# A change to a kernel

A Trainium2 kernel in raw Bass. Each change is traced through the code before it is run; then its result is given, and at the end why.

## The inputs

From the reference program:

~~~python
D_MODEL = 1024
BATCH = 1
SEQ = 128
DEPTH = 1
DEC_BATCH = 1
DEC_SEQ = 512
PAST_LEN = 128
GRID_W = 64
EPS = 1e-6
HY_CH = 512
HY_SHORT = 3
HY_EMB = 33
HY_FILT_HID = 64
HY_MIN_DECAY = math.log(1e-2) / 1.5
HY_MAX_DECAY = math.log(1e-2) / 0.3
GLA_HEADS = 4
GLA_DK = 64
GLA_DV = 128
GLA_KEY = GLA_HEADS * GLA_DK
GLA_VAL = GLA_HEADS * GLA_DV
GLA_RANK = 16
GLA_GATE_NORM = 16.0
GLA_CHUNK = 64
MIX_W = HY_CH + GLA_VAL
IN_COLS = 3 * HY_CH + 2 * GLA_KEY + 2 * GLA_VAL + 2 * GLA_RANK
PEER_HEADS = 8
PEER_NKEYS = 128
PEER_EXPERTS = PEER_NKEYS * PEER_NKEYS
PEER_DQ = 256
PEER_TOPK = 16
PEER_BLOCK = 128
kernel_name = "hyena_gla_peer_diffusion_step"
~~~

The reference program's inputs, by name, type and shape:

~~~text
x_prompt: float32 [1, 128, 1024]
x_sample: float32 [1, 512, 1024]
state_gla: float32 [1, 1, 2, 4, 64, 128]
c: float32 [1, 1024]
c_ctx: float32 [1024]
w_ada: float32 [1, 1024, 6144]
b_ada: float32 [1, 6144]
norm_pre1: float32 [1, 1024]
norm_post1: float32 [1, 1024]
norm_pre2: float32 [1, 1024]
norm_post2: float32 [1, 1024]
w_in: float32 [1, 1024, 3104]
hy_conv_w: float32 [1, 3, 1536]
hy_conv_b: float32 [1, 1536]
hf_w1: float32 [1, 33, 64]
hf_b1: float32 [1, 64]
hf_w2: float32 [1, 64, 64]
hf_b2: float32 [1, 64]
hf_w3: float32 [1, 64, 1024]
hf_freq: float32 [1, 64]
hy_bias: float32 [1, 512]
gla_w2_f: float32 [1, 16, 256]
gla_b_f: float32 [1, 256]
gla_w2_b: float32 [1, 16, 256]
gla_b_b: float32 [1, 256]
gla_norm: float32 [1, 128]
w_out: float32 [1, 1024, 1024]
peer_wq: float32 [1, 1024, 2048]
peer_keys: float32 [1, 8, 2, 128, 128]
peer_u: float32 [1, 16384, 1024]
peer_v: float32 [1, 16384, 1024]
~~~

## The kernel

This version passes the check below. Parts that the changes do not touch are left out, as marked.

~~~python
import math
from contextlib import ExitStack
import numpy as np
import concourse.bass as bass
from concourse import mybir
ALU = mybir.AluOpType
ACT = mybir.ActivationFunctionType
AX_X = mybir.AxisListType.X
F32 = mybir.dt.float32
F32R = mybir.dt.float32r
U32 = mybir.dt.uint32
U16 = mybir.dt.uint16
BF16 = mybir.dt.bfloat16
P = 128
D = 1024
KD = D // P
LP, LS = 128, 512
T = LP + LS
TH = T // 2
NT = T // P
# ... lines 21 to 32 left out
PH, NKEYS, TOPK = 8, 128, 16
HP = 2 * PH
HK = PH * TOPK
NBLK = 128
# ... lines 37 to 47 left out
C_ALL = C_GB + 4
NADA = 12
# ... lines 50 to 56 stand in the diff
BLK_C = BLK_A + NTD * NB_B
RING = 8
R2 = 4
# ... lines 60 to 68 stand in the diff
MIX_ORDER = [("mix", 0), ("mix", 1), ("mix", 2), ("turn", 0), ("mix", 3), ("turn", 1), ("mix", 4), ("turn", 2),
             ("turn", 3), ("ada", 10), ("turn", 4), ("ada", 11)]
# ... lines 71 to 73 left out
def seq_of(tile):
    return 0 if tile == 0 else 1
# ... lines 76 to 82 stand in the diff
    with ctx:
        base = 16 * KiB + 256
        def at(name, kib, shape, dt=F32):
            return nc.alloc_sbuf_tensor_at(name, shape, dt, offset=int(base + kib * KiB))
        def sem(name):
            return ctx.enter_context(nc.semaphore(name))
# ... lines 89 to 125 left out
        mix_sb = at("mix_sb", 148, [P, NT, D])
        diag = at("diag", 168, [P, 2, 512])
        sq_scr = at("sq_scr", 172, [P, D])
        h2T = at("h2T", 128, [P, KD, T])
        scores = at("scores", 148, [P, NT, HP, NKEYS])
        keysT = at("keysT", 188, [P, HP, NKEYS])
# ... lines 132 to 138 stand in the diff
        cols_hk = at("cols_hk", 28, [P, 3, TD])
# ... lines 140 to 160 stand in the diff
        vlo = at("vlo", 187, [P, R2, D], F32R)
        vgat = at("vgat", 40, [P, GSLOT, D])
        y0 = at("y0", 56, [P, D])
        x1b = at("x1b", 60, [P, NT, D])
        yout = at("yout", 80, [P, NT, D])
# ... lines 166 to 171 left out
        ident = small("ident", [P, 128])
# ... lines 173 to 200 left out
        selw = at("selw", 188, [P, NT, 3, HK])
        work = at("work", 140, [P, 10, HK])
        itopf = at("itopf", 145, [P, HP, 16])
        ps = ctx.enter_context(nc.psum_tensor("ps", [P, 8, 512], F32))
        order = ["fa_p", "fa_s", "ada0", "fb_p", "fb_s", "ada1", "adc0", "ada2"]
# ... lines 206 to 220 left out
        order += [f"kv{c}{d}" for c, d in KV_ORDER]
        for c in range(NT):
            order += [f"at{c}0", f"at{c}1"] + {0: ["ada8"], 1: ["ada9"], 2: ["adc8"], 3: ["adc9"]}.get(c, [])
            order += [f"o{c - 1}"] if c else []
        order += [f"o{NT - 1}"]
        order += [f"gr0{s}{h}" for s in range(2) for h in range(2)]
# ... lines 227 to 233 stand in the diff
                order += [f"gr1{s}{h_}" for s in range(2) for h_ in range(2)]
            else:
                order += [f"sc{h-1}p", f"sc{h-1}s"]
        order += [f"sc{HP-1}p", f"sc{HP-1}s"]
        unit = {u: n for n, u in enumerate(order)}
# ... lines 239 to 241 left out
        def bank(u, a=0, b=512):
# ... lines 243 to 246 left out
        def wait_unit(eng, u):
            eng.wait_ge(bank_full, unit[u] + 1)
        def drain_of(u):
            return drained[unit[u] % 8]
        def wait_drained(eng, u):
            eng.wait_ge(drained[unit[u] % 8], unit[u] // 8 + 1)
# ... lines 253 to 307 left out
        h2lo_ready = sem("h2lo_ready")
# ... lines 309 to 319 left out
        def last_unit(l):
            kind, i = l
# ... lines 322 to 335 left out
        x1_stored = sem("x1_stored")
        ld_x1 = sem("ld_x1")
        idx_ready = sem("idx_ready")
        u_gathered = [sem(f"u_gathered{b}") for b in range(GSLOT)]
        v_gathered = [sem(f"v_gathered{b}") for b in range(GSLOT)]
        dot_done = sem("dot_done")
        dots_gelu = sem("dots_gelu")
        w0_ready = sem("w0_ready")
        y0_zero = sem("y0_zero")
        v_added = sem("v_added")
# ... lines 346 to 353 left out
        gelu_done = sem("gelu_done")
        topk_exp_in = sem("topk_exp_in")
        topk_exp = sem("topk_exp")
# ... lines 357 to 369 stand in the diff
        w_ready = sem("w_ready")
        whi_ready = sem("whi_ready")
        wlo_ready = sem("wlo_ready")
        y_ssq = sem("y_ssq")
        y_ms = sem("y_ms")
        y_rt = sem("y_rt")
# ... lines 376 to 383 stand in the diff
                body(it, False, *more)
        def y_bank(t):
# ... lines 386 to 388 left out
        def _(sp_):
# ... lines 390 to 399 left out
            def load_w(l):
                kind, i = l
# ... lines 402 to 441 left out
            sp_.dma_start(x_dram.rearrange("(t p) d -> p t d", p=P), x_sb[:]).then_inc(x1_stored, 16)
            load_w(loads[-1])
            def load_u(n, slot):
                sp_.dma_start(uraw[:, slot], u_t[bass.ds(n, 1)].rearrange("o p k e -> p (o k) e")
# ... lines 446 to 452 stand in the diff
                load_u(n, n)
            def step_a(it, first):
# ... lines 455 to 466 left out
            def step_b(it, first):
                for b in range(NB_B):
                    n = it * NB_B + b + BLK_A
                    store_a(n, b % 4)
                    sp_.wait_ge(uhi_ready, n + 1)
                    sp_.wait_ge(ulo_ready, n + 1)
                    load_u(n + 4, b % 4)
                    if b == 0 and not first:
                        store_g(it * 2 - 1, 1, 1)
                    elif b == HALF:
                        store_g(it * 2, 0, 1)
                    elif b % HALF == HALF - 1:
                        half = b // HALF
                        sp_.wait_ge(gate_staged, it * 32 + 16 * (half + 1))
                        store_g(it * 2 + half, half, 0)
            loop(sp_, NTD, step_b)
            store_g(NTD * 2 - 1, 1, 1)
            def load_2(n):
                b = n % R2
# ... lines 486 to 499 stand in the diff
                store_a(n, n % 4)
                if n + 4 < NBLK:
# ... lines 502 to 504 left out
                if n == BLK_C + 4:
                    for b in range(2):
                        sp_.wait_ge(g_stored[b], 32 * NTD)
                    for b in range(4):
                        sp_.wait_ge(a_stored[b], 16 * (BLK_C // 4))
# ... lines 510 to 512 left out
            for b in range(4):
                sp_.wait_ge(a_stored[b], 16 * (NBLK // 4))
# ... lines 515 to 519 left out
            sp_.wait_ge(h_full, NBLK)
# ... lines 521 to 526 left out
        def _(pe):
            def rows(t):
                return slice(t * P, (t + 1) * P)
            def transposes(u, pieces):
                wait_bank_free(pe, u)
                for j, a in enumerate(pieces):
                    last = pe.transpose(bank(u, j * P, (j + 1) * P), a, ident[:])
                last.then_inc(bank_full, 1)
            def both(up, us, m, pieces, wait=None):
                wait_bank_free(pe, up)
# ... lines 537 to 631 left out
            for c in range(CT):
                cc = slice(c * P, (c + 1) * P)
                up, us = f"yi{c}p", f"yi{c}s"
                wait_bank_free(pe, up)
                pe.matmul(bank(up, 0, LP), Yc[:, 0, cc], tabp[:, 2], start=True, stop=False)
                pe.matmul(bank(up, 0, LP), Yn[:, 0, cc], tabp[:, 3], start=False, stop=True).then_inc(bank_full, 1)
# ... lines 638 to 724 left out
            for kind, t in MIX_ORDER:
# ... lines 726 to 733 left out
                elif kind == "ada":
                    ada(t)
                else:
                    pe.wait_ge(xn2_ready, t + 1)
                    for h in range(2):
# ... lines 739 to 746 stand in the diff
                wait_drained(pe, f"q{h}s")
                wait_bank_free(pe, f"sc{h}p")
                pe.matmul(bank(f"sc{h}p", 0, NKEYS), qbuf[:, h % 2, 0:LP], keysT[:, h, :], start=True, stop=True
# ... lines 750 to 755 left out
            def three_parts(ua, ub, whi_, wlo_):
                wait_bank_free(pe, ua)
                wait_bank_free(pe, ub)
                for k in range(KD):
                    for j, (w, h) in enumerate(((whi_, h2hi), (whi_, h2lo), (wlo_, h2hi))):
                        st, en = k == 0 and j == 0, k == KD - 1 and j == 2
                        first = pe.matmul(bank(ua, 0, TH), w[:, k, :], h[:, k, 0:TH], start=st, stop=en)
                        last = pe.matmul(bank(ub, 0, TH), w[:, k, :], h[:, k, TH:T], start=st, stop=en)
                first.then_inc(bank_full, 1)
                last.then_inc(bank_full, 1)
            pe.wait_ge(h2lo_ready, NT)
# ... lines 767 to 775 left out
            for b in range(8):
                pe.wait_ge(drained[b], len([u for u in order if unit[u] % 8 == b]))
            def first_products(n, b, first, beside=None):
                pe.wait_ge(uhi_ready, n + 1)
                pe.wait_ge(ulo_ready, n + 1)
                if not (first and b < 4):
                    pe.wait_ge(gelu_done, n - 3)
# ... lines 783 to 789 stand in the diff
                    if beside:
                        beside(k)
            def step_a(it, first):
                for b in range(4):
                    first_products(it * 4 + b, b, first)
            def slots_to_rows(d):
                if d >= NTD:
                    return
                pe.wait_ge(sel_ready, d + 1)
                if d >= 2:
                    pe.wait_ge(cl_drained, d - 1)
                for j in range(3):
                    last = pe.transpose(ps[:, 6 + d % 2, j * P:(j + 1) * P], selw[:, 1 + d, j, :], ident[:])
                last.then_inc(cl_full, 1)
# ... lines 804 to 810 stand in the diff
                        tok = it * P + q
                        quad = q // 4
                        if q % 4 == 0 and not (first and quad < 4):
                            pe.wait_ge(gate_staged, it * 32 + quad - 3)
                        pe.wait_ge(onehot_ready, tok + 1)
                        if k == 0:
                            pe.wait_ge(onehot_j_ready, it * NB_B + b + 1)
# ... lines 818 to 824 stand in the diff
                pe.wait_ge(vhi_ready, n + 1)
                pe.wait_ge(whi_ready, n + 1)
                pe.wait_ge(vlo_ready, n + 1)
                pe.wait_ge(wlo_ready, n + 1)
# ... lines 829 to 834 left out
            def step_2(it, first):
                for b in range(R2):
                    second_ready(it * R2 + b)
                    for t in range(1, NT):
                        if first and b == 0 and t == 1:
                            pe.wait_ge(gate_staged, TD // 4)
                        if first and b == 0 and t == 3:
                            pe.wait_ge(gelu_done, NBLK)
                        last = second_products(b, t, first and b == 0, False)
                    last.then_inc(s2_used, 1)
# ... lines 845 to 854 left out
        def _(dve):
            chain = [0]
            def seq(ins):
                chain[0] += 1
                ins.then_inc(seq_dve, 1)
                dve.wait_ge(seq_dve, chain[0])
            def rsqrt_mean(row, n, width, ms, rt, parts=1):
# ... lines 862 to 864 left out
                dve.tensor_scalar(v, v, 1.0 / width, EPS, ALU.mult, ALU.add).then_inc(ms, 1)
# ... lines 866 to 873 left out
            for layer, (name, b) in enumerate((("fa", 0), ("fb", 1))):
                for s in "ps":
# ... lines 876 to 878 left out
                    dve.tensor_scalar(ft[:, 0, c0:c1], bank(u, 0, c1 - c0)[0:HID], hfc[:, b:b + 1], hfc[:, 2:3],
                                      ALU.add, ALU.mult).then_inc(drain_of(u), 1)
# ... lines 881 to 887 left out
            def modulation(i):
# ... lines 889 to 891 left out
                dve.tensor_tensor(mod[:, 4 * i:4 * i + 4, :], seq_pair,
                                  colv[:, C_BADA + 4 * i:C_BADA + 4 * i + 4].unsqueeze(2).broadcast_to([P, 4, 2]),
                                  ALU.add).then_inc(drain_of(u), 1)
# ... lines 895 to 898 left out
            for t in range(NT):
# ... lines 900 to 907 left out
                dve.tensor_tensor(km[:, t], ytmp[:, 0], ytmp[:, 1], ALU.subtract).then_inc(kpm_ready, 1)
# ... lines 909 to 1100 left out
            def rsqrt_of(v, ms, rt, n):
                dve.tensor_scalar(v, v, 1.0 / D, EPS, ALU.mult, ALU.add).then_inc(ms, 1)
                dve.wait_ge(rt, n)
                seq(dve.reciprocal(v, v))
            def mixed(t):
# ... lines 1106 to 1110 left out
                dve.tensor_tensor(x_sb[:, t], x_sb[:, t], mix_sb[:, t], ALU.add).then_inc(x1_ready, 1)
# ... lines 1112 to 1140 left out
            pos = work[:, 1].bitcast(U32)
            def best_experts(t):
                val4 = sval[:, t].rearrange("p (h w) k -> p h w k", w=2)
                seq(dve.tensor_copy(itopf[:], sidx[:, t]))
                off = 0
                for a0, na, nb in CAND:
                    last = dve.tensor_tensor(cand[:, :, off:off + na * nb].rearrange("p h (a b) -> p h a b", b=nb),
                                             val4[:, :, 0, a0:a0 + na].unsqueeze(3).broadcast_to([P, PH, na, nb]),
                                             val4[:, :, 1, 0:nb].unsqueeze(2).broadcast_to([P, PH, na, nb]), ALU.add)
                    off += na * nb
                seq(last)
                for h in range(PH):
                    c_ = cand[:, h]
                    b0, b1 = best[:, 16 * h:16 * h + 8], best[:, 16 * h + 8:16 * h + 16]
                    seq(dve.max(b0, c_))
                    seq(dve.match_replace(crep[:], b0, c_, NEG))
                    dve.max_index(pos[:, 16 * h:16 * h + 8], b0, c_)
                    seq(dve.max(b1, crep[:]))
                    seq(dve.max_index(pos[:, 16 * h + 8:16 * h + 16], b1, crep[:]))
                bv = best.rearrange("p (h k) -> p h k", k=TOPK)
                seq(dve.tensor_tensor(selw[:, t, 2].rearrange("p (h k) -> p h k", k=TOPK), bv,
                                      bv[:, :, 0:1].broadcast_to([P, PH, TOPK]), ALU.subtract))
                sh = [work[:, 2 + j].bitcast(U32) for j in range(4)]
                ra, rb, tmp = work[:, 6], work[:, 7], work[:, 8]
                for j in range(4):
                    last = dve.tensor_scalar(sh[j], pos, 4 - j, None, ALU.logical_shift_right)
                seq(last)
                seq(dve.scalar_tensor_tensor(ra, sh[1], -2.0, sh[0], ALU.add, ALU.max))
                seq(dve.scalar_tensor_tensor(ra, sh[2], -8.0, ra, ALU.add, ALU.max))
                seq(dve.scalar_tensor_tensor(ra, sh[3], -24.0, ra, ALU.add, ALU.max))
                seq(dve.tensor_scalar(rb, ra, 8.0, 16.0, ALU.mult, ALU.add))
                seq(dve.scalar_tensor_tensor(rb, ra, 16.0, rb, ALU.mult, ALU.min))
                for m, c in ((4.0, 32.0), (2.0, 48.0)):
                    seq(dve.tensor_scalar(tmp, ra, m, c, ALU.mult, ALU.add))
                    seq(dve.tensor_tensor(rb, rb, tmp, ALU.min))
                seq(dve.tensor_tensor(rb, pos, rb, ALU.subtract))
                i4 = itopf[:].rearrange("p (h w) k -> p h w k", w=2)
                for j, rank in enumerate((ra, rb)):
                    seq(dve.tensor_tensor(oneh[:], rank.unsqueeze(2).broadcast_to([P, HK, 16]),
                                          iota[:, 0:16].unsqueeze(1).broadcast_to([P, HK, 16]), ALU.is_equal))
                    o4 = oneh[:].rearrange("p (h k) a -> p h k a", k=TOPK)
                    seq(dve.tensor_tensor(o4, o4, i4[:, :, j, :].unsqueeze(2).broadcast_to([P, PH, TOPK, 16]), ALU.mult))
                    seq(dve.tensor_reduce(selw[:, t, j], oneh[:], AX_X, ALU.add))
            dve.wait_ge(h2lo_ready, NT)
            dve.wait_ge(stored, 16)
            for h in range(HP):
                up, us = f"sc{h}p", f"sc{h}s"
                wait_unit(dve, up)
                dve.tensor_copy(scores[:, 0, h], bank(up, 0, NKEYS)).then_inc(drain_of(up), 1)
                wait_unit(dve, us)
                dve.tensor_copy(scores[:, 1:NT, h], bank(us).rearrange("p (t n) -> p t n", n=NKEYS)).then_inc(drain_of(us), 1)
                wait_drained(dve, up)
                wait_drained(dve, us)
# ... lines 1194 to 1206 stand in the diff
            for t in range(NT):
                ev = selw[:, t, 2].rearrange("p (h k) -> p h k", k=TOPK)
                seq(dve.tensor_reduce(work[:, 2, 0:PH], ev, AX_X, ALU.add))
# ... lines 1210 to 1216 stand in the diff
            for d in range(NTD):
                dd = slice(d * P, (d + 1) * P)
                dve.wait_ge(cl_full, d + 1)
                c3 = cols_hk[:, 0:3, dd]
                dve.tensor_copy(c3, ps[:, 6 + d % 2, 0:3 * P].rearrange("p (j n) -> p j n", j=3)).then_inc(cl_drained, 1)
                dve.wait_ge(cl_drained, d + 1)
            dve.wait_ge(x1_stored, 16)
            dve.wait_ge(ulo_ready, BLK_A + 1)
            def split_u(n, b):
                dve.wait_ge(uhi_ready, n + 1)
# ... lines 1227 to 1246 stand in the diff
                        dve.wait_ge(onehot_used, q + 1 - RING)
                    dve.tensor_scalar(eA[:, q % RING], iota[:], cols_hk[:, 0, q:q + 1], cols_hk[:, 2, q:q + 1],
# ... lines 1249 to 1294 stand in the diff
                rsqrt_of(v, y_ms, y_rt, n + 1)
                y_ = y0[:] if t == 0 else ps[:, y_bank(t):y_bank(t) + 2, :].rearrange("p a e -> p (a e)")
                seq(dve.scalar_tensor_tensor(yout[:, t], y_, v, g2row[:, seq_of(t)], ALU.mult, ALU.mult))
                dve.tensor_tensor(yout[:, t], yout[:, t], x1b[:, t], ALU.add).then_inc(y_fin, 1)
# ... lines 1299 to 1302 left out
        def _(act):
            chain = [0]
            def seq(ins):
                chain[0] += 1
                ins.then_inc(seq_act, 1)
                act.wait_ge(seq_act, chain[0])
            def move(u, dst, src=None, func=ACT.Copy, **kw):
                wait_unit(act, u)
                act.activation(dst, bank(u) if src is None else src, func, **kw).then_inc(drain_of(u), 1)
# ... lines 1312 to 1397 left out
            def mixed(t):
                for h in range(2):
# ... lines 1400 to 1402 left out
                    act.activation(mix_sb[:, t, h * 512:(h + 1) * 512], bank(u), ACT.Copy).then_inc(drain_of(u), 1)
# ... lines 1404 to 1411 left out
            def turned(t):
                for h in range(2):
                    wait_drained(act, f"tr2_{t}{h}")
                act.activation(h2hi[:, :, t * P:(t + 1) * P], h2T[:, :, t * P:(t + 1) * P], ACT.Copy).then_inc(h2hi_ready, 1)
            for kind, t in MIX_ORDER:
                if kind == "ada":
                    mod_row(t)
# ... lines 1419 to 1425 stand in the diff
                    wait_w(act, l)
                if h >= 2:
                    wait_unit(act, f"q{h - 2}s")
                act.activation(qwhi[:, h % 2], wtile(l)[:, :, (h % 4) * P:(h % 4 + 1) * P], ACT.Copy).then_inc(qwhi_ready, 1)
            act.wait_ge(h2lo_ready, NT)
            split_q(0)
            for h in range(HP):
# ... lines 1433 to 1436 left out
                for a, s in enumerate("ps"):
                    u = f"q{h}{s}"
# ... lines 1439 to 1444 stand in the diff
                    act.wait_ge(h_full, n - 1)
                    act.wait_ge(ulo_ready, n - 1)
                act.activation(uhi[:, b % 2], uraw[:, b % 4], ACT.Copy).then_inc(uhi_ready, 1)
            def n_round(n, b):
                return (n - b % 4) * 4 + 16
            def gelu(n, b, first):
# ... lines 1451 to 1457 stand in the diff
                gelu(n, b, first)
            def stage(it, b, first):
                for quad in range(QB * b, QB * b + QB):
# ... lines 1461 to 1464 left out
                    act.activation(gst[:, half, :, off:off + 4], ps[:, 4 + quad % 4, :].rearrange("p (q i) -> p i q", q=4),
                                   ACT.Copy).then_inc(gate_staged, 1)
            def slot_keys(m):
                act.wait_ge(cl_drained, m // NB_B + 1)
                if m >= 2:
                    act.wait_ge(onehot_used, TB * (m - 1))
                for k in range(TB):
                    q = TB * m + k
# ... lines 1473 to 1483 stand in the diff
                for b in range(4):
                    pair(it * 4 + b, b, False, False)
            for n in range(BLK_A - 4, BLK_A):
                if n == BLK_A - 2:
                    act.wait_ge(topk_exp_in, 1)
                    act.activation(selw[:, :, 2], selw[:, :, 2], ACT.Exp).then_inc(topk_exp, 1)
# ... lines 1490 to 1531 stand in the diff
                else:
                    act.wait_ge(y_tile, t)
                y_ = y0[:] if t == 0 else ps[:, y_bank(t):y_bank(t) + 2, :].rearrange("p a e -> p (a e)")
                act.activation(junk[:], y_, ACT.Square, accum_out=stat[:, 0, t:t + 1]).then_inc(y_ssq, 1)
# ... lines 1536 to 1538 left out
        def _(pool):
# ... lines 1540 to 1547 left out
            for t in range(NT):
                tt = slice(t * P, (t + 1) * P)
                pool.wait_ge(h2hi_ready, t + 1)
                pool.tensor_tensor(h2lo[:, :, tt], h2T[:, :, tt], h2hi[:, :, tt].bitcast(F32), ALU.subtract).then_inc(h2lo_ready, 1)
            for h in range(HP):
# ... lines 1553 to 1556 left out
                pool.tensor_tensor(qwlo[:, h % 2], wtile(l)[:, :, (h % 4) * P:(h % 4 + 1) * P], qwhi[:, h % 2].bitcast(F32),
                                   ALU.subtract).then_inc(qwlo_ready, 1)
            def split_u(n, b, first):
                pool.wait_ge(uhi_ready, n + 1)
                if not (first and b < 2):
                    pool.wait_ge(h_full, n - 1)
                pool.tensor_tensor(ulo[:, b % 2], uraw[:, b % 4], uhi[:, b % 2].bitcast(F32), ALU.subtract).then_inc(ulo_ready, 1)
# ... lines 1564 to 1582 stand in the diff
                step_u(it, False)
            pool.wait_ge(x1_stored, 16)
            pool.wait_ge(idx_ready, 1)
            for k in range(GSLOT):
                gather_u(k)
# ... lines 1588 to 1597 stand in the diff
            for k in range(GSLOT, HK):
# ... lines 1599 to 1615 left out
    C, S = tables(LS)
    fwd = np.stack([C, S], 1).reshape(4, P, 2, LS).transpose(1, 0, 2, 3)
    inv = np.stack([C.T / LS, S.T / LS], 1).reshape(4, P, 2, LS).transpose(1, 0, 2, 3)
    C, S = tables(LP)
# ... lines 1620 to 1657 left out
        args.append(nc.dram_tensor(name, shape, F32, kind="ExternalOutput").ap())
# ... lines 1659 to 1665 left out
~~~

## The check

Each version is built for the chip and then run in the instruction-level simulator with its race detector on. The run must end, and the outputs must be finite and agree with the reference within bounds. A version can fail by a data race, a semaphore race, a deadlock, NaN or inf, wrong values, a read of memory that it has not written, or a refusal by the build. The simulator fills memory that was never written with NaN and refuses most reads of bytes that still belong to an earlier tile.

## Change 1, to the kernel above

~~~diff
--- before.py
+++ after.py
@@ -50,7 +50,9 @@
 ADA_1, ADA_2 = 4, 10
 TD = T - P
 NTD = TD // P
-BLK_A = 40
+TU = NT - 1
+TA = TD - P
+BLK_A = 52
 NB_B = 16
 QB = P // 4 // NB_B
 TB = 4 * QB
@@ -60,9 +62,31 @@
 GSLOT = 4
 THALF = P // 2
 NHALF = TD // THALF
+POOL_FROM = 24
+NDOT = 2 * HK
+U_LAST = 44
 DOTS_B = 2
-DOTS_IT = DOTS_B * NB_B
-POOL_FROM = 8
+DOTS_C = 3
+GELU_U = U_LAST + 1
+TURN_U = U_LAST + 2
+def dots_before(n):
+    m = n - BLK_A
+    if m <= U_LAST:
+        return -(-HK * m // (U_LAST + 1))
+    if n <= BLK_C:
+        return HK + DOTS_B * (m - U_LAST - 1)
+    d = dots_before(BLK_C)
+    if n <= NBLK:
+        return d + DOTS_C * (n - BLK_C)
+    return min(NDOT, d + DOTS_C * (NBLK - BLK_C) + 3 * (n - NBLK) // 2)
+def dots_at(n):
+    return range(dots_before(n), dots_before(n + 1))
+GELU_P = next(n for n in range(NBLK) if dots_before(NBLK + n) == NDOT) + 1
+V_FROM = GELU_P + 2
+def values_before(n):
+    return max(0, -(-HK * (n - V_FROM) // (NBLK - V_FROM)))
+def values_at(n):
+    return range(values_before(n), values_before(n + 1))
 T_EARLY = 4
 CAND = [(0, 2, 16), (2, 2, 8), (4, 4, 4), (8, 8, 2)]
 NCAND = sum(na * nb for _, na, nb in CAND)
@@ -76,7 +100,7 @@
 def bass_hybrid_layer(nc, x, cvec, w_ada, w_in, w_out, w_q, cols, hfcols, hf_w1, hf_w2, hf_w3,
                       gla_w2, gnorm, state, keys_t, u_t, u_rows, v_tab, zfeat, decay, tab_fwd, tab_inv, tab_p,
                       masks, ident_d, iota_d, out, out_state):
-    a_dram = nc.dram_tensor("gelu_scratch", [NBLK, P, TD], F32, kind="Internal").ap()
+    a_dram = nc.dram_tensor("gelu_scratch", [P, NBLK, TA], F32, kind="Internal").ap()
     g_dram = nc.dram_tensor("gate_scratch", [NHALF, P, NBLK, THALF], F32, kind="Internal").ap()
     x_dram = nc.dram_tensor("residual_scratch", [T, D], F32, kind="Internal").ap()
     ctx = ExitStack()
@@ -132,7 +156,7 @@
         qbuf = at("qbuf", 28, [P, 2, T])
         qwhi = at("qwhi", 128, [P, 2, KD, 128], F32R)
         qwlo = at("qwlo", 136, [P, 2, KD, 128], F32R)
-        srep = at("srep", 147.5, [P, NKEYS])
+        srep = at("srep", 201, [P, NKEYS])
         crep = at("crep", 128, [P, NCAND])
         cand = at("cand", 129, [P, PH, NCAND])
         oneh = at("oneh", 132, [P, HK, 16])
@@ -140,21 +164,20 @@
         uraw = at("uraw", 80, [P, 4, KD, 128])
         uhi = at("uhi", 96, [P, 2, KD, 128], F32R)
         ulo = at("ulo", 104, [P, 2, KD, 128], F32R)
-        aout = at("aout", 112, [P, 4, TD])
+        aout = at("aout", 112, [P, 4, TA])
         eA = at("eA", 122, [P, RING, 128])
         eB = at("eB", 126, [P, 2, TB, 128])
         gst = at("gst", 139, [P, 2, 128, 64])
         ugat = at("ugat", 0, [P, GSLOT, D])
-        junk = at("junk", 16, [P, D])
-        h2row = at("h2row", 36, [P, D])
-        idx0 = at("idx0", 120, [P, HK], U32)
-        dots = at("dots", 120.5, [P, DOTS_IT])
-        acur = at("acur", 120.625, [P, DOTS_IT])
-        w0 = at("w0", 121, [P, HK])
-        gate0 = at("gate0", 121.5, [P, HK])
-        vraw = at("vraw", 122, [P, 4, D])
-        ain = at("ain", 139, [P, 4, TD])
-        gin = [at(f"gin{b}", k, [P, NHALF, R2, THALF]) for b, k in enumerate((147, 112))]
+        junk = at("junk", 134, [P, D])
+        h2row = [at("h2row_u", 36, [P, D]), at("h2row_p", 16, [P, D])]
+        h2turn = at("h2turn", 144, [P, D])
+        idxs = at("idxs", 118, [P, 2, HK], U32)
+        dots = at("dots", 119, [P, 2, HK])
+        gate_s = at("gate_s", 120, [P, 2, HK])
+        vraw = [at(f"vraw{b}", k, [P, D]) for b, k in enumerate((122, 126, 130, 28))]
+        ain = [at(f"ain{b}", k, [P, R2, TA]) for b, k in enumerate((139, 96))]
+        gin = [at(f"gin{b}", k, [P, NHALF, R2, THALF]) for b, k in enumerate((147, 104))]
         whi = at("whi", 155, [P, R2, TD], F32R)
         wlo = at("wlo", 163, [P, R2, TD], F32R)
         vhi = at("vhi", 171, [P, R2, D], F32R)
@@ -227,7 +250,7 @@
         order += [f"ot{c}" for c in range(NT)]
         for kind, t in MIX_ORDER:
             order += {"mix": [f"mx0{t}", f"mx1{t}"], "turn": [f"tr2_{t}0", f"tr2_{t}1"], "ada": [f"ada{t}"]}[kind]
-        order += ["adc10", "adc11", "hr0", "hr1"]
+        order += ["adc10", "adc11"] + [f"h{x}{h}" for x in "up" for h in range(2)]
         for h in range(HP):
             order += [f"q{h}p", f"q{h}s"]
             if h == 0:
@@ -357,13 +380,15 @@
         sel_ready = sem("sel_ready")
         cl_full = sem("cl_full")
         cl_drained = sem("cl_drained")
+        h2row_ready = sem("h2row_ready")
+        w_turned = sem("w_turned")
         onehot_ready = sem("onehot_ready")
         onehot_j_ready = sem("onehot_j_ready")
         onehot_used = sem("onehot_used")
         gate_full = sem("gate_full")
         gate_staged = sem("gate_staged")
         v_landed = [sem(f"v_landed{b}") for b in range(4)]
-        a_landed = [sem(f"a_landed{b}") for b in range(4)]
+        a_landed = [sem(f"a_landed{b}") for b in range(2)]
         g_landed = [sem(f"g_landed{b}") for b in range(2)]
         vhi_ready = sem("vhi_ready")
         vlo_ready = sem("vlo_ready")
@@ -376,8 +401,7 @@
         y_fin = sem("y_fin")
         stored = sem("stored")
         assert len(loads) % 3 == 0
-        assert BLK_A % 4 == 0 and BLK_C % 4 == 0 and BLK_C + 8 < NBLK and DOTS_IT * NTD == HK
-        IT_2 = NBLK // TOPK
+        assert BLK_A % 4 == 0 and BLK_C % 4 == 0 and BLK_C + 8 < NBLK and TURN_U + 1 == (NTD - 1) * NB_B - 1
         def loop(eng, n, body, *more):
             body(0, True, *more)
             with eng.Fori(1, n) as it:
@@ -446,7 +470,7 @@
                               ).then_inc(u_landed[slot], 16)
             def store_a(n, slot):
                 sp_.wait_ge(gelu_done, n + 1)
-                sp_.dma_start(a_dram[bass.ds(n, 1)].rearrange("o p t -> p (o t)"), aout[:, slot]
+                sp_.dma_start(a_dram[:, bass.ds(n, 1), :].rearrange("p o t -> p (o t)"), aout[:, slot]
                               ).then_inc(a_stored[slot], 16)
             wait_unit(sp_, last_unit(loads[-3]))
             for n in range(4):
@@ -486,14 +510,14 @@
                 if n >= R2:
                     sp_.wait_ge(vhi_ready, n - R2 + 1)
                     sp_.wait_ge(vlo_ready, n - R2 + 1)
-                sp_.dma_start(vraw[:, b], v_tab[n * P:(n + 1) * P, :]).then_inc(v_landed[b], 16)
-                if n >= R2:
-                    sp_.wait_ge(whi_ready, n - R2 + 1)
-                    sp_.wait_ge(wlo_ready, n - R2 + 1)
-                sp_.dma_start(ain[:, b], a_dram[n]).then_inc(a_landed[b], 16)
+                sp_.dma_start(vraw[b][:], v_tab[n * P:(n + 1) * P, :]).then_inc(v_landed[b], 16)
             def load_gates(m):
                 if m >= 2:
                     sp_.wait_ge(w_ready, R2 * (m - 1))
+                sp_.dma_start(ain[m % 2][:].rearrange("p i t -> p (i t)"),
+                              a_dram[:, R2 * m:R2 * (m + 1), :].rearrange("p i t -> p (i t)")).then_inc(a_landed[m % 2], 16)
+                if m >= 2:
+                    sp_.wait_ge(wlo_ready, R2 * (m - 1))
                 sp_.dma_start(gin[m % 2][:].rearrange("p c i t -> p c (i t)"),
                               g_dram[:, :, R2 * m:R2 * (m + 1), :].rearrange("c p i t -> p c (i t)")).then_inc(g_landed[m % 2], 16)
             for n in range(BLK_C, NBLK):
@@ -739,8 +763,9 @@
                         transposes(f"tr2_{t}{h}", [mix_sb[:, t, (4 * h + j) * P:(4 * h + j + 1) * P] for j in range(4)])
             for i in range(ADA_2, NADA):
                 ada_cols(i)
-            for h in range(2):
-                transposes(f"hr{h}", [h2T[:, 4 * h + j, 0:P] for j in range(4)])
+            for x, t in (("u", TU), ("p", 0)):
+                for h in range(2):
+                    transposes(f"h{x}{h}", [h2T[:, 4 * h + j, rows(t)] for j in range(4)])
             pe.wait_ge(ld_keys, 16)
             def key_scores(h):
                 wait_drained(pe, f"q{h}p")
@@ -783,7 +808,7 @@
                 for k in range(KD):
                     parts = ((uhi, h2hi), (uhi, h2lo), (ulo, h2hi))
                     for j, (w, h) in enumerate(parts):
-                        last = pe.matmul(ps[:, b % 4, :], w[:, b % 2, k, :], h[:, k, LP:T],
+                        last = pe.matmul(ps[:, b % 4, 0:TA], w[:, b % 2, k, :], h[:, k, LP:LP + TA],
                                          start=(k == 0 and j == 0), stop=(k == KD - 1 and j == 2))
                     if k == KD - 1:
                         last.then_inc(h_full, 1)
@@ -804,7 +829,7 @@
             loop(pe, BLK_A // 4 - 1, step_a)
             for n in range(BLK_A - 4, BLK_A):
                 first_products(n, n % 4, False, slots_to_rows if n == BLK_A - 1 else None)
-            def step_b(it, first):
+            def step_b(it, first, turn_after=None):
                 for b in range(NB_B):
                     def gate_matrix(k):
                         q = 4 * QB * b + k
@@ -818,7 +843,12 @@
                         o_ = ps[:, 4 + quad % 4, (q % 4) * P:(q % 4 + 1) * P]
                         pe.matmul(o_, eB[:, b % 2, k], eA[:, q % RING], start=True, stop=True).then_inc(onehot_used, 1)
                     first_products(it * NB_B + b + BLK_A, b, False, gate_matrix)
-            loop(pe, NTD, step_b)
+                    if b == turn_after:
+                        pe.wait_ge(w0_ready, 1)
+                        pe.transpose(ps[:, b % 4, TA:TD], dots[:, 0, :], ident[:]).then_inc(w_turned, 1)
+            loop(pe, NTD - 2, step_b)
+            step_b(NTD - 2, False, TURN_U % NB_B)
+            step_b(NTD - 1, False)
             for n in range(BLK_C, NBLK):
                 first_products(n, n % 4, False)
             def second_ready(n):
@@ -1194,13 +1224,15 @@
                 for t in range(T_EARLY):
                     best_keys(t, h)
             wait_gate_rows(1)
-            best_experts(0)
-            seq(dve.scalar_tensor_tensor(work[:, 9], selw[:, 0, 0], float(NKEYS), selw[:, 0, 1], ALU.mult, ALU.add))
-            dve.tensor_copy(idx0[:], work[:, 9]).then_inc(idx_ready, 1)
             for t in range(T_EARLY, NT):
                 for h in range(HP):
                     best_keys(t, h)
-            for t in range(1, NT):
+            dve.wait_ge(h2row_ready, 1)
+            for x, t in enumerate((TU, 0)):
+                best_experts(t)
+                seq(dve.scalar_tensor_tensor(work[:, 9], selw[:, t, 0], float(NKEYS), selw[:, t, 1], ALU.mult, ALU.add))
+                dve.tensor_copy(idxs[:, x], work[:, 9]).then_inc(idx_ready, 1)
+            for t in range(1, TU):
                 best_experts(t)
             dve.sem_inc(topk_exp_in, 1)
             dve.wait_ge(topk_exp, 1)
@@ -1210,7 +1242,10 @@
                 seq(dve.reciprocal(work[:, 2, 0:PH], work[:, 2, 0:PH]))
                 norm = work[:, 2, 0:PH].unsqueeze(2).broadcast_to([P, PH, TOPK])
                 if t == 0:
-                    seq(dve.tensor_tensor(gate0[:].rearrange("p (h k) -> p h k", k=TOPK), ev, norm, ALU.mult))
+                    seq(dve.tensor_tensor(gate_s[:, 1].rearrange("p (h k) -> p h k", k=TOPK), ev, norm, ALU.mult))
+                elif t == TU:
+                    dve.tensor_tensor(gate_s[:, 0].rearrange("p (h k) -> p h k", k=TOPK), ev, norm, ALU.mult).then_inc(sel_ready, 1)
+                    dve.wait_ge(sel_ready, t)
                 else:
                     dve.tensor_tensor(ev, ev, norm, ALU.mult).then_inc(sel_ready, 1)
                     dve.wait_ge(sel_ready, t)
@@ -1227,20 +1262,20 @@
                 dve.wait_ge(h_full, n - 1)
                 dve.tensor_tensor(ulo[:, b % 2], uraw[:, b % 4], uhi[:, b % 2].bitcast(F32), ALU.subtract).then_inc(ulo_ready, 1)
             def dot(g):
-                r, k = g // DOTS_IT, g % DOTS_IT
-                if k == 0 and r:
-                    dve.wait_ge(dots_gelu, r)
+                x, k = g // HK, g % HK
                 if g:
                     dve.wait_ge(dot_done, g)
                 dve.wait_ge(u_gathered[g % GSLOT], 16 * (g // GSLOT + 1))
-                dve.tensor_tensor_reduce(junk[:], ugat[:, g % GSLOT], h2row[:], 1.0, 0.0, ALU.mult, ALU.add,
-                                         dots[:, k:k + 1]).then_inc(dot_done, 1)
-            def slot_weights(r):
-                hk = slice(r * DOTS_IT, (r + 1) * DOTS_IT)
-                dve.wait_ge(dots_gelu, r + 1)
-                dve.tensor_tensor(w0[:, hk], acur[:], gate0[:, hk], ALU.mult).then_inc(w0_ready, 1)
+                dve.tensor_tensor_reduce(junk[:], ugat[:, g % GSLOT], h2row[x][:], 1.0, 0.0, ALU.mult, ALU.add,
+                                         dots[:, x, k:k + 1]).then_inc(dot_done, 1)
+            def slot_weights(x):
+                dve.wait_ge(dots_gelu, x + 1)
+                dve.tensor_tensor(dots[:, x], dots[:, x], gate_s[:, x], ALU.mult).then_inc(w0_ready, 1)
             for n in range(BLK_A, BLK_C):
                 m = n - BLK_A
+                if m == TURN_U + 1:
+                    dve.wait_ge(w_turned, 1)
+                    seq(dve.tensor_copy(cols_hk[:, 2, TA:TD], ps[:, TURN_U % NB_B % 4, TA:TD]))
                 for k in range(TB):
                     q = TB * m + k
                     if q >= RING:
@@ -1249,46 +1284,49 @@
                                       ALU.is_equal, ALU.mult).then_inc(onehot_ready, 1)
                     if k == 4:
                         split_u(n + 1, n + 1)
-                if m % NB_B == 2 and m >= NB_B:
-                    slot_weights(m // NB_B - 1)
-                for e in range(DOTS_B):
-                    dot(DOTS_B * m + e)
-            for n in range(BLK_C + 1, NBLK):
-                split_u(n, n)
-            def weight(it, b):
-                s, m = b % R2, b // R2
-                dve.wait_ge(a_landed[s], it * 64 + 16 * (m + 1))
-                dve.wait_ge(g_landed[m % 2], it * 32 + 16 * (m // 2 + 1))
-                a_ = ain[:, s].rearrange("p (c t) -> p c t", t=THALF)
-                dve.tensor_tensor(a_, a_, gin[m % 2][:, :, s], ALU.mult).then_inc(w_ready, 1)
-            def low_parts(n, s):
+                if m == TURN_U:
+                    slot_weights(0)
+                for g in dots_at(n):
+                    dot(g)
+            for n in range(BLK_C, NBLK):
+                if n + 1 < NBLK:
+                    split_u(n + 1, n + 1)
+                for g in dots_at(n):
+                    dot(g)
+            def weight(n):
+                s, m = n % R2, n // R2
+                if s == 0:
+                    dve.wait_ge(a_landed[m % 2], 16 * (m // 2 + 1))
+                    dve.wait_ge(g_landed[m % 2], 16 * (m // 2 + 1))
+                g_ = gin[m % 2][:, 0:TA // THALF, s]
+                dve.tensor_tensor(g_, g_, ain[m % 2][:, s].rearrange("p (c t) -> p c t", t=THALF), ALU.mult).then_inc(w_ready, 1)
+            def low_parts(n):
+                s = n % R2
                 dve.wait_ge(vhi_ready, n + 1)
-                dve.tensor_tensor(vlo[:, s], vraw[:, s], vhi[:, s].bitcast(F32), ALU.subtract).then_inc(vlo_ready, 1)
+                dve.tensor_tensor(vlo[:, s], vraw[s][:], vhi[:, s].bitcast(F32), ALU.subtract).then_inc(vlo_ready, 1)
                 dve.wait_ge(whi_ready, n + 1)
-                dve.tensor_tensor(wlo[:, s], ain[:, s], whi[:, s].bitcast(F32), ALU.subtract).then_inc(wlo_ready, 1)
-            def add_value(it, b, first):
-                n = it * TOPK + b
-                s = b % GSLOT
-                dve.wait_ge(v_gathered[s], it * 64 + 16 * (b // GSLOT + 1))
-                if first and b == 0:
-                    dve.tensor_scalar(y0[:], vgat[:, s], w0[:, 0:1], None, ALU.mult).then_inc(v_added, 1)
+                dve.tensor_tensor(wlo[:, s].rearrange("p (c t) -> p c t", t=THALF), gin[n // R2 % 2][:, :, s],
+                                  whi[:, s].bitcast(F32).rearrange("p (c t) -> p c t", t=THALF), ALU.subtract).then_inc(wlo_ready, 1)
+            def add_value(g):
+                s = g % GSLOT
+                dve.wait_ge(v_gathered[s], 16 * (g // GSLOT + 1))
+                if g == 0:
+                    dve.tensor_scalar(y0[:], vgat[:, s], dots[:, 1, 0:1], None, ALU.mult).then_inc(v_added, 1)
                 else:
-                    dve.wait_ge(v_added, n)
-                    dve.scalar_tensor_tensor(y0[:], vgat[:, s], w0[:, bass.ds(n, 1)], y0[:], ALU.mult, ALU.add
+                    dve.wait_ge(v_added, g)
+                    dve.scalar_tensor_tensor(y0[:], vgat[:, s], dots[:, 1, g:g + 1], y0[:], ALU.mult, ALU.add
                                              ).then_inc(v_added, 1)
-            def step_2(it, first, last):
-                for b in range(TOPK):
-                    n = it * TOPK + b
-                    if not (last and b == TOPK - 1):
-                        weight(it, b + 1)
-                    low_parts(n, b % R2)
-                    add_value(it, b, first)
-            slot_weights(NTD - 1)
-            weight(0, 0)
-            step_2(0, True, False)
-            with dve.Fori(1, IT_2 - 1) as it:
-                step_2(it, False, False)
-            step_2(IT_2 - 1, False, True)
+            weight(0)
+            for n in range(NBLK):
+                if n + 1 < NBLK:
+                    weight(n + 1)
+                low_parts(n)
+                for g in dots_at(NBLK + n):
+                    dot(g)
+                if n == GELU_P + 1:
+                    slot_weights(1)
+                for g in values_at(n):
+                    add_value(g)
             def finish(n, t):
                 dve.wait_ge(y_ssq, n + 1)
                 v = stat[:, 0, t:t + 1]
@@ -1419,7 +1457,11 @@
                 else:
                     (mixed if kind == "mix" else turned)(t)
             for h in range(2):
-                move(f"hr{h}", h2row[:, h * 512:(h + 1) * 512])
+                move(f"hu{h}", h2row[0][:, h * 512:(h + 1) * 512])
+            act.wait_ge(h2lo_ready, NT)
+            wait_unit(act, "hp1")
+            for h in range(2):
+                move(f"hp{h}", h2turn[:, h * 512:(h + 1) * 512])
             def split_q(h):
                 l = ("q", 512 * (h // 4))
                 if h % 4 == 0:
@@ -1439,6 +1481,9 @@
                     move(u, qbuf[:, h % 2, a * TH:(a + 1) * TH], bank(u, 0, TH))
                 if h == 0:
                     gate_rows(1)
+            wait_drained(act, "hp1")
+            act.wait_ge(x1_stored, 16)
+            act.activation(h2row[1][:], h2turn[:], ACT.Copy).then_inc(h2row_ready, 1)
             def split_u(n, b, first):
                 act.wait_ge(u_landed[b % 4], n_round(n, b))
                 if not (first and b < 2):
@@ -1451,7 +1496,7 @@
                 act.wait_ge(h_full, n + 1)
                 if not first:
                     act.wait_ge(a_stored[b % 4], (n - b % 4) * 4)
-                act.activation(aout[:, b % 4], ps[:, b % 4, :], ACT.Gelu_apprx_tanh).then_inc(gelu_done, 1)
+                act.activation(aout[:, b % 4], ps[:, b % 4, 0:TA], ACT.Gelu_apprx_tanh).then_inc(gelu_done, 1)
             split_u(0, 0, True)
             def pair(n, b, first, first_split):
                 split_u(n + 1, b + 1, first_split)
@@ -1473,11 +1518,9 @@
                     last = act.activation(eB[:, m % 2, k], iota[:], ACT.Abs, bias=cols_hk[:, 1, q:q + 1], scale=-1.0)
                 seq(last)
                 act.activation(eB[:, m % 2], eB[:, m % 2], ACT.Relu, bias=1.0, scale=-1.0).then_inc(onehot_j_ready, 1)
-            def slot_gelu(r, first):
-                act.wait_ge(dot_done, DOTS_IT * (r + 1))
-                if not first:
-                    act.wait_ge(w0_ready, r)
-                act.activation(acur[:], dots[:], ACT.Gelu_apprx_tanh).then_inc(dots_gelu, 1)
+            def slot_gelu(x):
+                act.wait_ge(dot_done, HK * (x + 1))
+                act.activation(dots[:, x], dots[:, x], ACT.Gelu_apprx_tanh).then_inc(dots_gelu, 1)
             for b in range(4):
                 pair(b, b, True, b == 0)
             with act.Fori(1, BLK_A // 4 - 1) as it:
@@ -1490,42 +1533,41 @@
                 if n == BLK_A - 1:
                     slot_keys(0)
                 pair(n, n % 4, False, False)
-            def step_b(it, first, second):
+            def step_b(it, first):
                 for b in range(NB_B):
                     n = it * NB_B + b + BLK_A
                     split_u(n + 1, b + 1, False)
-                    if b == 0 and not first:
-                        slot_gelu(it - 1, second)
+                    if n == BLK_A + GELU_U:
+                        slot_gelu(0)
                     if n + 1 < BLK_C:
                         slot_keys(n + 1 - BLK_A)
                     stage(it, b, first)
                     gelu(n, b, False)
             for it in range(NTD):
-                step_b(it, it == 0, it == 1)
-            def high_v(n, s, pos, first):
-                if not first:
+                step_b(it, it == 0)
+            def high_v(n):
+                s = n % R2
+                if n >= R2:
                     act.wait_ge(s2_used, n - R2 + 1)
-                act.wait_ge(v_landed[s], pos)
-                act.activation(vhi[:, s], vraw[:, s], ACT.Copy).then_inc(vhi_ready, 1)
-            def high_w(n, s):
+                act.wait_ge(v_landed[s], 16 * (n // R2 + 1))
+                act.activation(vhi[:, s], vraw[s][:], ACT.Copy).then_inc(vhi_ready, 1)
+            def high_w(n):
                 act.wait_ge(w_ready, n + 1)
-                act.activation(whi[:, s], ain[:, s], ACT.Copy).then_inc(whi_ready, 1)
+                act.activation(whi[:, n % R2].rearrange("p (c t) -> p c t", t=THALF), gin[n // R2 % 2][:, :, n % R2], ACT.Copy
+                               ).then_inc(whi_ready, 1)
             for n in range(BLK_C, NBLK):
                 if n + 1 < NBLK:
                     split_u(n + 1, (n + 1) % 4, False)
-                if n == BLK_C + 1:
-                    slot_gelu(NTD - 1, False)
                 if n == NBLK - 1:
                     for b in range(R2):
-                        high_v(b, b, 16, True)
+                        high_v(b)
                 gelu(n, n % 4, False)
-            def step_2(it, first):
-                for b in range(TOPK):
-                    n = it * TOPK + b
-                    if not (first and b < R2):
-                        high_v(n, b % R2, it * 64 + 16 * (b // R2 + 1), False)
-                    high_w(n, b % R2)
-            loop(act, IT_2, step_2)
+            for n in range(NBLK):
+                if n >= R2:
+                    high_v(n)
+                high_w(n)
+                if n == GELU_P:
+                    slot_gelu(1)
             for t in range(NT):
                 if t == 0:
                     act.wait_ge(v_added, HK)
@@ -1564,19 +1606,17 @@
             def step_u(it, first):
                 for b in range(4):
                     split_u(it * 4 + b, b, first)
-            def gather_u(k):
-                if k >= HK:
-                    return
-                if k >= GSLOT:
-                    pool.wait_ge(dot_done, k - GSLOT + 1)
-                pool.indirect_dma_start(out=ugat[:, k % GSLOT], out_offset=None, in_=u_rows,
-                                        in_offset=bass.IndirectOffsetOnAxis(ap=idx0[:, k:k + 1], axis=0)
-                                        ).then_inc(u_gathered[k % GSLOT], 16)
+            def gather_u(g):
+                if g >= GSLOT:
+                    pool.wait_ge(dot_done, g - GSLOT + 1)
+                pool.indirect_dma_start(out=ugat[:, g % GSLOT], out_offset=None, in_=u_rows,
+                                        in_offset=bass.IndirectOffsetOnAxis(ap=idxs[:, g // HK, g % HK:g % HK + 1], axis=0)
+                                        ).then_inc(u_gathered[g % GSLOT], 16)
             def gather_v(k):
                 if k >= GSLOT:
                     pool.wait_ge(v_added, k - GSLOT + 1)
                 pool.indirect_dma_start(out=vgat[:, k % GSLOT], out_offset=None, in_=v_tab,
-                                        in_offset=bass.IndirectOffsetOnAxis(ap=idx0[:, k:k + 1], axis=0)
+                                        in_offset=bass.IndirectOffsetOnAxis(ap=idxs[:, 1, k:k + 1], axis=0)
                                         ).then_inc(v_gathered[k % GSLOT], 16)
             step_u(0, True)
             with pool.Fori(1, POOL_FROM // 4) as it:
@@ -1588,10 +1628,9 @@
             with pool.Fori(POOL_FROM // 4, BLK_A // 4) as it:
                 step_u(it, False)
             split_u(BLK_A, 0, False)
-            for n in range(NTD * NB_B):
-                if n:
-                    for e in range(DOTS_B):
-                        gather_u(DOTS_B * (n - 1) + e + GSLOT)
+            pool.wait_ge(idx_ready, 2)
+            for g in range(GSLOT, NDOT):
+                gather_u(g)
             pool.wait_ge(h_full, NBLK)
             for k in range(GSLOT):
                 gather_v(k)
~~~

### Trace

1. The diff, hunk by hunk.
 - Constants: `TU`=4, `TA`=384, `BLK_A`=52, so BLK_C=116. `POOL_FROM`=24, and new dot and value schedules.
 - `a_dram` becomes [P, NBLK, TA].
 - SBUF map: `srep` moves to 201 and `aout` shrinks to 6 KiB. `junk`, two `h2row`, `h2turn`, `idxs`, `dots`, `gate_s`, `vraw`, `ain` and `gin` move or are new.
 - Units `hu0`, `hu1`, `hp0`, `hp1` replace `hr0`, `hr1`. Semaphores `h2row_ready` and `w_turned` are new, and `a_landed` has two entries.
 - SP: new store and load patterns.
 - PE: products are 384 wide, and one extra transpose goes into bank `b % 4`, columns TA:TD.
 - DVE: tiles TU and 0 are handled as slots; `cols_hk` is overwritten; dots, weights and values are rescheduled.
 - ACT: `h2turn`, `slot_gelu(x)`, and `whi` is read from `gin`.
 - Pool: 256 gathers of u rows, then the v gathers.

2. Constants. The asserts read 52 % 4 = 0, 116 % 4 = 0, 124 < 128, and TURN_U + 1 = 47 = 3·16 − 1. All hold. `dots_before` gives 0 at n=52, 128 at m=45, 166 at n=116, 202 at n=128 and 256 at n=164. Hence GELU_P=37 and V_FROM=39. `values_before(39)`=0, `values_before(40)`=2, `values_before(128)`=128. Every dot and value is taken once.

3. Does the new SBUF map overlap live data? In KiB: aout 112-118, idxs 118-119, dots 119-120, gate_s 120-121, eA 122-126, eB 126-134, junk 134-138, gst 139-203. These are disjoint. With R2=4, ain0 is 139-145, gin0 147-155, ain1 96-102, gin1 104-112. `h2turn` 144-148 lies over the tail of `h2T` (128-148). ACT waits `h2lo_ready` NT and unit hp1 before writing it, so the Pool and PE reads are over. It also lies over `work` and `itopf`; DVE waits `h2row_ready` before `best_experts`, which closes that. `h2row_p` 16-20 is written after `x1_stored`. `vraw[3]` 28-32 lies over `cols_hk`; the printed `g_stored` wait of 32·NTD implies all gates are finished, though the `load_2` calls are left out. Neighbours of `srep` at 201 are left out.

4. Does SP reuse `ain` and `gin` correctly? `ain` group m waits `w_ready` 4(m−1), the last reader of group m−2. `gin` waits `wlo_ready` 4(m−1), after both `whi` and `wlo` read it. The new `wlo_ready` wait needs v blocks up to 4m−5 loaded; the call order is left out, so nothing is concluded. The store pattern [P, 1, TA] and the load of 4·384 contiguous elements agree.

5. Is the second index written over unsafely? `work[:, 9]` is rewritten for x=1 after the unwaited copy to `idxs[:, 0]`. Many `seq` waits on later DVE instructions lie between, on the strict FIFO engine. Pool waits `idx_ready` 1 for slots 0..3 and 2 for the rest. Closed.

6. The gate of the last tile. Rows of `selw[:, 4, 2]` go to `cols_hk` unnormalised. At m=47 DVE replaces columns 384:512, and eA first uses q=384 at m=48. The weight multiplies only `0:TA // THALF` = 6 of 8 halves, so tile 4 already carries its activation. Values are right.

7. Can the turn deadlock? DVE finishes dot 127 at m=44. ACT `slot_gelu(0)` at n=97 waits `dot_done` 128. DVE `slot_weights(0)` at m=46 waits `dots_gelu` 1. PE after n=98 waits `w0_ready` 1, and DVE at m=47 waits `w_turned` 1. For n=98 PE needs eA up to q=375 (m=46), eB(46) (ACT at n=97) and ulo(98) (DVE at m=45). All precede. No cycle.

8. Which bank does the transpose use, and who reads it? At it=2, b=14, n=98, the products fill `ps[:, 2, 0:TA]`, and the last matmul increments `h_full` to 99. Then PE runs `pe.transpose(ps[:, b % 4, TA:TD], dots[:, 0, :], ident[:])`, writing bank 2. ACT's `gelu(98)` runs `act.wait_ge(h_full, n + 1)` and reads `ps[:, 2, 0:TA]`. Does anything hold one behind the other? PE waits only `w0_ready` 1, which comes from DVE at m=46, behind `slot_gelu(0)` of ACT's n=97 iteration but not behind `gelu(98)`. ACT does not wait `w_turned`. So the two are free to overlap. The bytes are disjoint, but the bank and all four quadrants are the same. The Trainium skill's PSUM page says TensorE writing and ScalarE reading one bank × quadrant at once collide, even at disjoint columns.

9. The DVE read of `ps[:, 2, TA:TD]` at m=47 waits only `w_turned`, so it is likewise unordered with `gelu(98)`, another pair on one bank. The next product in bank 2, n=102, waits `gelu_done` 99 and gates for q≥384, which follow the DVE copy. That later side closes.

10. Slot weights of tile 0. ACT `slot_gelu(1)` follows `high_w(37)` and waits `dot_done` 256, reached by DVE at n=35. DVE at n=38 runs `slot_weights(1)`, writing `dots[:, 1]` with only `.then_inc(w0_ready, 1)`. At n=39 `add_value(0)` reads `dots[:, 1, 0:1]` as a pointer scalar. Which waits lie between? `weight(40)` waits SP landings gated at most by `wlo_ready` 36. `low_parts(39)` waits `vhi_ready` 40 and `whi_ready` 40; the latter rests on `w_ready` 40 from `weight(39)`, issued before `slot_weights(1)`. `v_gathered[0]` comes from Pool, behind dots. None proves `slot_weights(1)` complete. The earlier version had `weight(0)` after the slot weights and waited `whi_ready` 1, which did order it.

11. Does the engine's own order cover step 10? The Trainium skill's VectorE page says the per-operation DRAIN does not make a same-engine read-after-write safe, and that one intervening operation removed the stale read as measured. Three operations intervene, so the value is probably right, but no semaphore orders the pair for a race detector. From g=1 on, the `v_added` wait covers it.

12. Remaining places. DVE splits 117..127 by `split_u(n + 1, n + 1)`, each once. Pool splits 0..52. PE `loop(pe, NTD - 2, step_b)` plus two calls gives four trips. ACT's `aout` write of 384 matches its tile. v gathers wait `h_full` NBLK before using 40-56.

13. Weighing. Arithmetic, schedules and reuse hold where printed. Two orderings are missing: the transpose into bank 2 beside `gelu(98)` (with the DVE read of that bank), met first, and `slot_weights(1)` to `add_value(0)`, met later. Both exist on every schedule as missing edges, although overlap in time is only likely. The forecast is a race report, most likely on PSUM bank 2.

Verdict before the run: it fails with a data race (chance of passing: 23 in 100).

### Result

The version failed with a data race.

~~~text
PsumBankConflict: PSUM bank conflict (core 0): Activation READ(ps) and the earlier PE WRITE(ps) both use PSUM bank 2, partitions 0-31, and nothing orders them: the earlier instruction is PE instruction #4575 and engine Activation is only synchronized with PE instructions through #4574.
Prior Instruction I-6062 :  PE Matmult wait:S[w0_ready]>=1 out=[dt.float32@ps_set+1408:[[4096, 128], [1, 128]]] in=[dt.float32@ident_131_set:[[128, 128], [1, 128]], dt.float32@dots_113_set:[[256, 128], [1, 128]]] start_tensor_calc=True stop_tensor_calc=True is_transpose=True tile_size=(128, 128) tile_position=(0, 0)  update:S[w_turned]++1
Current Instruction I-14615 : ACT Activation wait:S[a_stored2]>=384 out=[dt.float32@aout_103_set+768:[[1536, 128], [1, 384]]] in=[dt.float32@ps_set+1024:[[4096, 128], [1, 384]], 0, 1, 0] func=ActivationFunctionType.Gelu_apprx_tanh  update:S[gelu_done]++1
~~~

## Trying a fix

Step 8 found this: I-6062 is PE's transpose of `dots` into bank 2, I-14615 is ACT's `gelu(98)`; ACT knows PE through #4574, not #4575. PE must wait for `gelu_done` 99. The missing edge of step 10, before `add_value(0)`, is mended too.

~~~diff
--- before.py
+++ after.py
@@ -846,4 +846,5 @@
                     if b == turn_after:
                         pe.wait_ge(w0_ready, 1)
+                        pe.wait_ge(gelu_done, it * NB_B + b + BLK_A + 1)
                         pe.transpose(ps[:, b % 4, TA:TD], dots[:, 0, :], ident[:]).then_inc(w_turned, 1)
             loop(pe, NTD - 2, step_b)
@@ -1272,4 +1273,5 @@
                 dve.wait_ge(dots_gelu, x + 1)
                 dve.tensor_tensor(dots[:, x], dots[:, x], gate_s[:, x], ALU.mult).then_inc(w0_ready, 1)
+                dve.wait_ge(w0_ready, x + 1)
             for n in range(BLK_A, BLK_C):
                 m = n - BLK_A
~~~

With it=2 and b=14 the count is 99, so the transpose follows `gelu(98)`, and `w_turned` carries that order to the DVE read. `gelu(98)` needs products and gates that PE issued before the wait, so no cycle appears. The DVE wait counts its own increment. The later phase, with left-out SP loads over moved buffers, may still hide a fault; a pass is likelier. Chance of passing: 77 in 100.

The patched version passed the check.

The run confirms that both waits fit without a deadlock or wrong values; the patched version was not run on a chip. The patch cures the fault: the PE wait puts the transpose behind `gelu(98)`, and through `w_turned` the DVE copy too. It gives up PE's freedom to go on beside that Gelu. Holding `gelu(98)` for `w_turned` instead would leave the DVE copy unordered. The DVE wait was not tested alone.

## Why change 1 failed

The deciding rule is per bank and quadrant, not per column: two engines on one bank × quadrant need an order between them. The Trainium skill's PSUM page states it.

The kernel before the change had no such transpose. From the fifth block on, each of these product writes was held by `pe.wait_ge(gelu_done, n - 3)`, and each Gelu read by `h_full`.

A chip could be harmed too (not run). The PSUM page measures a collision error and mostly wrong reads when such accesses coincide, and only one gate matmul with its `onehot_ready` wait and the wait for `w0_ready` stand on PE between the products that release the Gelu and the transpose. Whether the two would coincide on a chip is not shown.

The trace in hindsight. Step 8 decided it: right bank, right `n`, right pair, right missing edge. Steps 2 and 7 hold where they bear on it: the dot counts 128, 166, 202 and 256, and the last token 375 at `n` = 98.

The result settles that disjoint columns do not excuse the pair. Step 9's pair, DVE's copy against `gelu(98)`, is not named by the message; the patched version orders it by the same PE wait.

Step 10's missing edge, `slot_weights(1)` to `add_value(0)`, is not named by the failing run either. The patched version closes it with `dve.wait_ge(w0_ready, x + 1)`; whether it would have failed alone was not run.

Steps 3 and 4 leaned partly on left-out lines, the neighbours of `srep` and the call order of the loads.

To carry over. When a change puts an extra TensorE write into spare columns of a PSUM bank after that bank's completion increment, check every other engine's access, read or write, to that bank in the quadrants that the write touches, not only to its columns. The earlier increment alone does not order the reader that it releases with the new write.
